# A change to a kernel

A Trainium2 kernel in raw Bass. Each change is traced through the code before it is run; then its result is given, and at the end why.

## The inputs

From the reference program:

~~~python
D_MODEL = 1024
BATCH = 1
SEQ = 512
DEPTH = 2
HEAD_DIM = 64
D_CONV = 512
D_LRU = 512
N_CONV_GROUPS = D_CONV // HEAD_DIM
N_LRU_HEADS = D_LRU // HEAD_DIM
D_MIX = D_CONV + D_LRU
D_IN = 3 * D_CONV + 2 * D_LRU
CONV_A_WIDTH = 3
CONV_B_WIDTH = 4
LRU_C = 8.0
D_FF = 3072
N_EXPERTS = 8
TOP_K = 2
D_FF_EXPERT = 3584
MOE_BLOCK = 128
N_DENSE = (DEPTH + 1) // 2
N_MOE = DEPTH // 2
EPS = 1e-6
kernel_name = "hymba_conv_rglru_moe_trunk"
_drawn_inputs = setup_inputs
def setup_inputs(seed: int = 0) -> dict:
    key = jax.random.key(seed)
    ks = jax.random.split(key, 24)
    f32 = jnp.float32
    def nrm(k, shape, fan_in):
        return jax.random.normal(k, shape, f32) * (fan_in ** -0.5)
    def gain(k, shape):
        return 1.0 + 0.05 * jax.random.normal(k, shape, f32)
    def small(k, shape):
        return 0.02 * jax.random.normal(k, shape, f32)
    u = jax.random.uniform(ks[10], (DEPTH, D_LRU), f32, 0.9, 0.999)
    s_root = u ** (1.0 / LRU_C)
    lam = jnp.log(s_root) - jnp.log1p(-s_root)
    return {
        "x": jax.random.normal(ks[0], (BATCH, SEQ, D_MODEL), f32),
        "norm_mix_g": gain(ks[1], (DEPTH, D_MODEL)),
        "w_in": nrm(ks[2], (DEPTH, D_MODEL, D_IN), D_MODEL),
        "conv_a_w": nrm(ks[3], (DEPTH, CONV_A_WIDTH, D_CONV), CONV_A_WIDTH),
        "conv_a_b": small(ks[4], (DEPTH, D_CONV)),
        "conv_b_w": nrm(ks[5], (DEPTH, CONV_B_WIDTH, D_LRU), CONV_B_WIDTH),
        "conv_b_b": small(ks[6], (DEPTH, D_LRU)),
        "lru_w_r": nrm(ks[7], (DEPTH, N_LRU_HEADS, HEAD_DIM, HEAD_DIM), HEAD_DIM),
        "lru_b_r": small(ks[8], (DEPTH, D_LRU)),
        "lru_w_i": nrm(ks[9], (DEPTH, N_LRU_HEADS, HEAD_DIM, HEAD_DIM), HEAD_DIM),
        "lru_b_i": small(ks[11], (DEPTH, D_LRU)),
        "lru_lambda": lam,
        "mix_out_g": gain(ks[12], (DEPTH, D_MIX)),
        "w_out": nrm(ks[13], (DEPTH, D_MIX, D_MODEL), D_MIX),
        "norm_ffn_g": gain(ks[14], (DEPTH, D_MODEL)),
        "ffn_w1": nrm(ks[15], (N_DENSE, D_MODEL, D_FF), D_MODEL),
        "ffn_w3": nrm(ks[16], (N_DENSE, D_MODEL, D_FF), D_MODEL),
        "ffn_w2": nrm(ks[17], (N_DENSE, D_FF, D_MODEL), D_FF),
        "router_w": nrm(ks[18], (N_MOE, D_MODEL, N_EXPERTS), D_MODEL),
        "expert_w1": nrm(ks[19], (N_MOE, N_EXPERTS, D_MODEL, D_FF_EXPERT), D_MODEL),
        "expert_w3": nrm(ks[20], (N_MOE, N_EXPERTS, D_MODEL, D_FF_EXPERT), D_MODEL),
        "expert_w2": nrm(ks[21], (N_MOE, N_EXPERTS, D_FF_EXPERT, D_MODEL), D_FF_EXPERT),
        "final_g": gain(ks[22], (D_MODEL,)),
    }
def setup_inputs(seed=0):
    import zlib
    import numpy as np
    out = dict(_drawn_inputs(seed))
    spreads = {}
    factors = {'lru_b_r': 4.31, 'lru_b_i': 5.647}
    for name, (base, spread) in spreads.items():
        noise = np.random.default_rng([zlib.crc32(name.encode()), seed]).standard_normal(out[name].shape)
        drawn = base * np.exp(spread * noise) if base else spread * noise
        out[name] = __import__('jax').numpy.asarray(drawn.astype(out[name].dtype))
    for name, factor in factors.items():
        out[name] = (out[name] * factor).astype(out[name].dtype)
    return out
~~~

## The kernel

This version passes the check below. Parts that the changes do not touch are left out, as marked.

~~~python
from contextlib import ExitStack
import concourse.bass as bass
from concourse import mybir
P = 128
F32 = mybir.dt.float32
F32R = mybir.dt.float32r
U32 = mybir.dt.uint32
I32 = mybir.dt.int32
ALU = mybir.AluOpType
ACT = mybir.ActivationFunctionType
AX = mybir.AxisListType.X
D = 1024
T = 512
KD = D // P
TB = T // P
# ... lines 16 to 18 left out
E = 8
# ... lines 20 to 22 left out
MIX_UNITS = 14
# ... lines 24 to 27 left out
WIN = 192
# ... lines 29 to 32 left out
LEAD = 5
MORE = (2 * T - 1) // WIN
DEEP = (T - 1) // WIN
VIS = E + MORE + 1
F0 = 2
FFN_BASE = MIX_UNITS
MIX1_BASE = FFN_BASE + 2 * 3 * FFN_G
MOE_BASE = MIX1_BASE + MIX_UNITS
# ... lines 41 to 46 left out
def build_program(nc, x, norm_mix_g, w_in, conv_a_w, conv_a_b, conv_b_w, conv_b_b, lru_w_r, lru_b_r,
                  lru_w_i, lru_b_i, lru_lambda, mix_out_g, w_out, norm_ffn_g, ffn_w1, ffn_w3, ffn_w2,
                  router_w, expert_w1, expert_w3, expert_w2, final_g, out):
    with ExitStack() as ctx:
# ... lines 51 to 57 left out
        XN = sb("XN", [P, 2, KD, T], F32R)
        RES = sb("RES", [P, TB, D], F32)
        OV = sb("OV", [P, 8192], F32)
        hid = sb("hid", [P, 2, 2 * HALF], F32R)
        ident = sb("ident", [P, P], F32)
# ... lines 63 to 67 left out
        RW = sb("RW", [P, KD, 2 * E], F32R)
# ... lines 69 to 71 left out
        addr = sb("addr", [P, 2, TB], U32)
        tok = sb("tok", [P, TB], U32)
        lists = sb("lists", [P, 2, VIS], U32)
        idx = sb("idx", [P, 2], U32)
        sizes = sb("sizes", [1, E], I32)
        table = sb("table", [1, 8], I32)
        PS = ctx.enter_context(nc.psum_tensor("PS", [P, 8, 512], F32))
        mhalf, eps1, tiny, warm = (small[:, i:i + 1] for i in range(4))
        Y = OV[:, 0:4096].rearrange("p (t n) -> p t n", t=KD)
        xc = OV[:, 4096:5120].rearrange("p (c n) -> p c n", c=2)
        sq = OV[:, 5632:6656].rearrange("p (c n) -> p c n", c=2)
        tT, tq, tS, tu = (OV[:, 5120 + 512 * i:5632 + 512 * i] for i in range(4))
        BD = OV[:, 7168:8192].rearrange("p (g j n) -> p g j n", g=2, j=JT)
        xt = OV[:, 0:2048].rearrange("p (b n) -> p b n", b=2)
        junk = OV[:, 2048:4096].rearrange("p (b n) -> p b n", b=2)
        gB = OV[:, 4096:5120]
        prow = OV[:, 5120:5248]
        XF = XN.rearrange("p a k n -> p (a k n)")
# ... lines 90 to 92 left out
        c1, s1, sl, c3, hm = (OV[:, 512 * i:512 * i + 512].rearrange("p (b n) -> p b n", b=2) for i in range(5))
        gath = OV[:, 2560:4608].rearrange("p (b n) -> p b n", b=2)
        yt = OV[:, 4608:6656].rearrange("p (b n) -> p b n", b=2)
        c1c = OV[:, 0:2048].rearrange("p (b n) -> p b n", b=2)
        sA, hM, sE, hE, tE = (OV[:, GROUP * i:GROUP * i + GROUP] for i in range(5))
        gF = OV[:, 7168:8192]
        rt = [OV[:, 6656 + 32 * i:6688 + 32 * i] for i in range(16)]
        r3 = [v.rearrange("p (b e) -> p b e", b=TB) for v in rt]
        eio = r3[15]
        vec = rt[14]
        m1, i1, m2, i2, gd, zero8 = (vec[:, a:b] for a, b in ((0, 4), (4, 8), (8, 12), (12, 16), (16, 20), (24, 32)))
        extra, cum, cumx, cbase = (rt[12][:, 8 * i:8 * i + 8] for i in range(4))
# ... lines 105 to 110 stand in the diff
        x_tok = nc.dram_tensor("x_tok", [T, D], F32)
        y_rows = nc.dram_tensor("y_rows", [VIS * WIN, D], F32)
        l_rows = nc.dram_tensor("l_rows", [WIN * VIS, 1], U32)
        names = """x0 x1 x2 x3 raw00 raw01 raw10 raw11 raw20 raw21 prm_in bd_in gB0_in gB_in gF_in rw_in
          const_ok bd_zero step prm_T prm_ok lam_exp sp_ok rw_hi rw_ok warm_up
          ss_done mean_done rs_done xt_done xT_done xhi_done xlo_done x_stored
          hi_done lo_done z_done xc_ready gr_used gc_used xa_used gate_done tr_done ti_done T_done S_done
          yout_done sq_done stat_done rt_done yn_done yhi_done ylo_done wout_done res_done
# ... lines 119 to 125 stand in the diff
            return v.rearrange("(k p) n -> p k n", p=P)
        win_v = [lanes(w_in[l]) for l in range(LAYERS)]
        wout_v = [lanes(w_out[l]) for l in range(LAYERS)]
# ... lines 129 to 133 left out
        done_at = {t: i for i, t in enumerate(Y_TILES[0] + Y_TILES[1])}
        def half(h):
            return slice(h * UNIT // 2, (h + 1) * UNIT // 2)
# ... lines 137 to 148 left out
        def first_windows(eng, visit):
            eng.wait_ge(s["sizes_ok"], 1)
            with eng.Fori(0, E) as v:
                c = eng.value_load(sizes[0:1, bass.ds(v, 1)], min_val=0, max_val=1)
# ... lines 153 to 156 left out
        def further_windows(eng, visit, *args):
            eng.wait_ge(s["table_ok"], 1)
            n_more = eng.value_load(table[0:1, 7:8], min_val=0, max_val=MORE)
            with eng.Fori(0, MORE) as j:
                with eng.If(j < n_more):
                    visit(j + E, *args)
# ... lines 163 to 166 left out
        def _(sp):
# ... lines 168 to 212 left out
            sp.wait_ge(s["table_ok"], 1)
# ... lines 214 to 229 left out
        def _(act):
# ... lines 231 to 245 left out
            def split(u0, du, q, halves=(0, 1)):
                r = u0 % RAW
                for h in halves:
                    act.wait_ge(s[f"raw{r}{h}"], q * 16 + 16 * (u0 // RAW + 1))
                    act.activation(whi[:, u0 % CONV, half(h)], raw[:, r, half(h)],
                                   ACT.Copy).then_inc(s["hi_done"], 1)
# ... lines 252 to 259 left out
            def x_hi(n):
# ... lines 261 to 263 left out
                act.activation(XN[:, 0, :, b * P:(b + 1) * P], src, ACT.Copy).then_inc(s["xhi_done"], 1)
# ... lines 265 to 298 left out
            def y_hi(l, t):
                act.wait_ge(s["yn_done"], 8 * l + done_at[t] + 1)
                act.activation(XN[:, 0, t, :], Y[:, t, :], ACT.Copy).then_inc(s["yhi_done"], 1)
            def mixer(l):
                for jj in range(2):
# ... lines 304 to 316 left out
                    act.activation(Y[:, 2 * jj:2 * jj + 2, :], PS[:, b:b + 2, :],
                                   ACT.Copy).then_inc(s["gc_used"], 1)
# ... lines 319 to 336 left out
            def hidden(u0, du, q, f0, df, n):
# ... lines 338 to 341 left out
                for i in range(4):
                    b, f = i % 2, f0 + i
                    act.wait_ge(s["w1_done"], df + (f + 1))
                    act.activation(c1[:, b, 0:n], PS[:, b, n:2 * n], ACT.Copy).then_inc(s["c1_done"], 1)
# ... lines 346 to 349 left out
                    act.activation(c3[:, b, 0:n], PS[:, 2 + b, n:2 * n], ACT.Copy).then_inc(s["c3_done"], 1)
# ... lines 351 to 353 left out
                    act.activation(hid[:, b, 0:n], hm[:, b, 0:n], ACT.Copy).then_inc(s["hh_done"], 1)
                    ahead(i, 2)
            def x_split(i):
                act.wait_ge(s["gT_done"], i * 2 + 1)
                for b in range(2):
                    act.activation(XH[:, 4 * b:4 * b + 4, :], PS[:, b, :].rearrange("p (k n) -> p k n", n=P),
                                   ACT.Copy).then_inc(s["ghi_done"], 1)
            def x_split_ext(i):
                act.wait_ge(s["gT_done"], i * 2 + 2)
                act.activation(XE[:, :, 0:EXT], e_T[:, :, 0:EXT], ACT.Copy).then_inc(s["ghi_done"], 1)
# ... lines 364 to 368 left out
            def silu(i, g, n, ext):
# ... lines 370 to 372 left out
                if ext:
                    act.activation(tE[0:EXT], PS[EXT:2 * EXT, 1, :], ACT.Copy).then_inc(s["e_up"], 1)
# ... lines 375 to 379 left out
            def gate_ext(i, g, n):
                act.wait_ge(s["unit_used"], i * UNITS + g * 6 + (CONV + n))
                act.activation(tE[0:EXT], PS[EXT:2 * EXT, 3, :], ACT.Copy).then_inc(s["e_gate"], 1)
# ... lines 383 to 388 left out
            def visit(i, ext):
# ... lines 390 to 417 left out
                if ext:
                    act.activation(yt[0:EXT, 1, :].rearrange("p (a n) -> p a n", a=2), PS[EXT:2 * EXT, 6:8, :],
                                   ACT.Copy).then_inc(s["y_part"], 1)
                else:
                    act.sem_inc(s["y_part"], 1)
                act.activation(yt[:, 0, :].rearrange("p (a n) -> p a n", a=2), PS[:, 4:6, :],
                               ACT.Copy).then_inc(s["y_evac"], 1)
                x_split_ext(i + 1)
                m_split(i, g, 9, 10)
            for l in range(LAYERS):
                if l:
                    act.wait_ge(s["zero_out"], 1)
# ... lines 430 to 432 left out
                if l == 0:
                    act.wait_ge(s["rw_in"], 16)
                    act.activation(RW[:, :, 0:E], praw, ACT.Copy).then_inc(s["rw_hi"], 1)
# ... lines 436 to 438 left out
                mixer(l)
                nxt = (FFN_BASE, MOE_BASE)[l]
                for i in range(2):
# ... lines 442 to 447 stand in the diff
                    act.activation(warm, mhalf, ACT.Silu).then_inc(s["warm_up"], 1)
# ... lines 449 to 457 stand in the diff
            act.activation(warm, mhalf, ACT.Silu).then_inc(s["warm_up"], 1)
            x_split(0)
# ... lines 460 to 466 left out
        def _(dve):
# ... lines 468 to 472 left out
            def step(ins):
                steps[0] += 1
                ins.then_inc(s["step"], 1)
                dve.wait_ge(s["step"], steps[0])
            def split(u0, du, halves=(0, 1)):
                w = u0 % CONV
                for h in halves:
                    dve.wait_ge(s["hi_done"], du * 2 + (2 * u0 + h + 1))
                    dve.tensor_tensor(wlo[:, w, half(h)], raw[:, u0 % RAW, half(h)], whi[:, w, half(h)].bitcast(F32),
                                      ALU.subtract).then_inc(s["lo_done"], 1)
            def mix_split(l, i):
                mix_gate(dve, l, i)
                split(base_of[l] + i, 0)
            def mean(n):
                dve.wait_ge(s["ss_done"], n + 1)
                dve.tensor_scalar(SM[:, 20 + n:21 + n], SM[:, n:n + 1], 1.0 / D, EPS, ALU.mult,
                                  ALU.add).then_inc(s["mean_done"], 1)
            def x_lo(n):
# ... lines 491 to 493 left out
                cols = slice(b * P, (b + 1) * P)
                dve.tensor_tensor(XN[:, 1, :, cols], src, XN[:, 0, :, cols].bitcast(F32),
                                  ALU.subtract).then_inc(s["xlo_done"], 1)
            def norm(q, add):
                for b in range(TB):
# ... lines 499 to 504 left out
                    if b >= 2:
                        dve.wait_ge(s["xT_done"], n - 1)
                        if q == 3:
                            dve.wait_ge(s["x_stored"], 16 * (b - 1))
                    dve.wait_ge(s["rs_done"], n + 1)
                    dve.scalar_tensor_tensor(xt[:, b % 2, :], RES[:, b, :], SM[:, 40 + n:41 + n], gB, ALU.mult,
                                             ALU.mult).then_inc(s["xt_done"], 1)
# ... lines 512 to 527 left out
            def lru(l, jj, c):
# ... lines 529 to 540 left out
                dve.tensor_tensor(Y[:, t, :], tS, Y[:, t, :], ALU.mult).then_inc(s["yout_done"], 1)
            def pair_norm(l, p):
                dve.wait_ge(s["rt_done"], 4 * l + p + 1)
                step(dve.reciprocal(PS[:, 6:8, :], PS[:, 6:8, :]))
                for c in range(2):
                    t = Y_TILES[p // 2][2 * (p % 2) + c]
                    g = C_MG + 8 * l + t
                    dve.scalar_tensor_tensor(Y[:, t, :], Y[:, t, :], prm[:, g:g + 1], PS[:, 6 + c, :], ALU.mult,
                                             ALU.mult).then_inc(s["yn_done"], 1)
# ... lines 550 to 553 left out
            def mixer(l):
                for jj in range(2):
# ... lines 556 to 585 left out
                    dve.tensor_tensor(Y[:, 2 * jj:2 * jj + 2, :], Y[:, 2 * jj:2 * jj + 2, :], PS[:, b:b + 2, :],
                                      ALU.mult).then_inc(s["yout_done"], 2)
# ... lines 588 to 598 left out
            def add_mixer(l):
                def add(b):
                    dve.wait_ge(s["wout_done"], TB * l + b + 1)
                    p = 2 * (b % 2)
                    dve.tensor_tensor(RES[:, b, :].rearrange("p (a n) -> p a n", a=2),
                                      RES[:, b, :].rearrange("p (a n) -> p a n", a=2), PS[:, p:p + 2, :],
                                      ALU.add).then_inc(s["res_done"], 1)
                return add
            def hidden(u0, du, f0, df, n):
# ... lines 608 to 611 left out
                for i in range(4):
# ... lines 613 to 622 left out
                    dve.tensor_tensor(hm[:, b, 0:n], hm[:, b, 0:n], sl[:, b, 0:n],
                                      ALU.mult).then_inc(s["hm_done"], 1)
# ... lines 625 to 702 left out
            def constants():
                dve.wait_ge(s["rw_hi"], 1)
                dve.tensor_tensor(RW[:, :, E:2 * E], praw, RW[:, :, 0:E].bitcast(F32),
                                  ALU.subtract).then_inc(s["rw_ok"], 1)
                step(dve.tensor_scalar(prm2[:, 0:16], prm[:, C_BR:C_BR + 16], 0.5, None, ALU.mult))
                step(dve.tensor_scalar(lamw[:, 16:24], lam, -2.0, 0.0, ALU.mult, ALU.max))
# ... lines 709 to 712 left out
                step(dve.tensor_tensor(sx, ye, r, ALU.mult))
                step(dve.tensor_tensor(s2, sx, sx, ALU.mult))
                step(dve.tensor_scalar(pl, s2, 1.0 / 17, None, ALU.mult))
                for k in range(15, 1, -2):
                    step(dve.scalar_tensor_tensor(pl, pl, 1.0 / k, s2, ALU.add, ALU.mult))
                step(dve.scalar_tensor_tensor(pl, pl, 1.0, sx, ALU.add, ALU.mult))
                dve.scalar_tensor_tensor(prm2[:, C_SP2:C_SP2 + 8], pl, 4.0, lamw[:, 16:24], ALU.mult,
# ... lines 720 to 723 left out
            dve.scalar_tensor_tensor(lamw[:, 0:8], lam, -1.0, lam, ALU.mult, ALU.max).then_inc(s["prm_ok"], 1)
            for l in range(LAYERS):
# ... lines 726 to 729 left out
                    constants()
                mixer(l)
                nxt = (FFN_BASE, MOE_BASE)[l]
# ... lines 733 to 741 stand in the diff
                        dve.wait_ge(s["w2_done"], F0 + (h + 1) * 2 * FFN_G)
                        for c in range(2):
                            r = RES[:, 2 * h + c, :].rearrange("p (a n) -> p a n", a=2)
                            dve.tensor_tensor(r, r, PS[:, 4 + 2 * c:6 + 2 * c, :],
                                              ALU.add).then_inc(s["y_evac"], 1)
            def each(v):
# ... lines 748 to 757 stand in the diff
                step(dve.scalar_tensor_tensor(eq, eio, -float(E), eq, ALU.add, ALU.mult))
                step(dve.tensor_reduce(i, eq, AX, ALU.min))
                step(dve.scalar_tensor_tensor(mask, eio, -float(E), each(i), ALU.add, ALU.is_equal))
            pick(L, m1, i1, k1)
            step(dve.tensor_scalar(L2, k1, -2.0, 1.0, ALU.mult, ALU.add))
            step(dve.scalar_tensor_tensor(L2, L2, BIG, L, ALU.mult, ALU.min))
            pick(L2, m2, i2, k2)
            sel0 = pre[:, 0:E]
            pre3 = pre.rearrange("p (b e) -> p b e", e=E)
            step(dve.tensor_tensor(r3[10], k1, k2, ALU.add))
            step(dve.memset(sel0, 0.0))
            for b in range(TB):
                ins = dve.tensor_tensor(pre3[:, b + 1, :], pre3[:, b, :], r3[10][:, b, :], ALU.add)
                if b < TB - 1:
                    step(ins)
            ins.then_inc(s["sel_ok"], 1)
            dve.wait_ge(s["sel_ok"], 1)
            dve.tensor_tensor(gd, m2, m1, ALU.subtract).then_inc(s["gd_ok"], 1)
            step(dve.memset(zero8, 0.0))
            step(dve.memset(yt[0:WIN - P, 1, :], 0.0))
            dve.wait_ge(s["pos_done"], 1)
            step(dve.tensor_copy(pos, PS[:, 1, 0:40]))
# ... lines 780 to 788 stand in the diff
            step(dve.tensor_tensor_scan(cum, extra, zero8, 0.0, ALU.add, ALU.add))
            step(dve.tensor_tensor(cumx, cum, extra, ALU.subtract))
            step(dve.tensor_scalar(cumx, cumx, float(E - 1), None, ALU.add))
            step(dve.tensor_tensor(cbase, cumx, r3[15][:, 0, :], ALU.subtract))
            w1m = eq
            step(dve.tensor_scalar(w1m, rank, float(WIN), None, ALU.is_ge))
            step(dve.tensor_copy(wn, w1m))
            for d in range(2, DEEP + 1):
                step(dve.scalar_tensor_tensor(wn, rank, float(WIN * d), wn, ALU.is_ge, ALU.add))
            step(dve.tensor_tensor(ad, wn, every(cbase), ALU.add))
            step(dve.tensor_tensor(ad, ad, w1m, ALU.mult))
            step(dve.tensor_tensor(ad, ad, eio, ALU.add))
            step(dve.scalar_tensor_tensor(wn, wn, -float(WIN), rank, ALU.mult, ALU.add))
            step(dve.scalar_tensor_tensor(ad, wn, float(VIS), ad, ALU.mult, ALU.add))
            for n, k in enumerate((k1, k2)):
                step(dve.tensor_tensor(eq, ad, k, ALU.mult))
                step(dve.tensor_reduce((i1, i2)[n], eq, AX, ALU.add))
                ins = dve.tensor_copy(addr[:, n, :], (i1, i2)[n])
                if n == 0:
                    step(ins)
            ins.then_inc(s["addr_ok"], 1)
            step(dve.memset(m1, 0.0))
            ev = rt[0]
            for j in range(MORE + 1):
                step(dve.tensor_scalar(eq[:, 0, :], cum, float(j), None, ALU.is_le))
                step(dve.tensor_reduce(ev[:, j:j + 1], eq[:, 0, :], AX, ALU.add))
            step(dve.tensor_scalar(ev[:, 0:MORE + 1], ev[:, 0:MORE + 1], float(E - 1), None, ALU.min))
            step(dve.tensor_copy(ev[:, 7:8], cum[:, E - 1:E]))
            if MORE + 1 < 7:
                step(dve.memset(ev[:, MORE + 1:7], 0.0))
            dve.tensor_copy(table[:, :], ev[0:1, 0:8]).then_inc(s["table_ok"], 1)
            dve.wait_ge(s["gate_exp"], 1)
# ... lines 821 to 828 stand in the diff
            dve.wait_ge(s["lo_done"], n_more * (2 * UNITS) + 2 * (MOE_BASE + E * UNITS + LEAD))
            dve.sem_inc(s["stream_end"], 1)
            dve.wait_ge(s["gF_in"], 16)
            for b in range(TB + 1):
                if b < TB:
                    g1, g2 = (raw[:, b % RAW, D * i:D * i + D] for i in range(2))
                    dve.wait_ge(s[f"fin{b}"], 32)
                    step(dve.scalar_tensor_tensor(RES[:, b, :], g1, gates[:, 0, b:b + 1], RES[:, b, :], ALU.mult,
                                                  ALU.add))
                    dve.scalar_tensor_tensor(RES[:, b, :], g2, gates[:, 1, b:b + 1], RES[:, b, :], ALU.mult,
                                             ALU.add).then_inc(s["fin_acc"], 1)
                    mean(4 * TB + b)
                if b:
                    n = 4 * TB + b - 1
                    dve.wait_ge(s["rs_done"], n + 1)
                    dve.scalar_tensor_tensor(RES[:, b - 1, :], RES[:, b - 1, :], SM[:, 40 + n:41 + n], gF, ALU.mult,
                                             ALU.mult).then_inc(s["fin_ready"], 1)
        @block.gpsimd
        def _(pool):
# ... lines 848 to 852 left out
            def gate_weights(l):
                for n, w in enumerate((lru_w_r, lru_w_i)):
# ... lines 855 to 861 left out
            made(pool.memset(ident[:, :], 0.0))
# ... lines 863 to 869 left out
            made(pool.memset(lists[:, :, :], 0))
            made(pool.iota(tok[:, :], pattern=[[P, TB]], base=0, channel_multiplier=1))
            pool.wait_ge(s["bd_zero"], k[0])
            made(pool.affine_select(out=ident[:, :], in_=ident[:, :], compare_op=ALU.not_equal, fill=1.0, base=0,
                                    pattern=[[-1, P]], channel_multiplier=1))
            made(pool.affine_select(out=tri[:, :], in_=tri[:, :], compare_op=ALU.is_gt, fill=0.0, base=0,
                                    pattern=[[1, P]], channel_multiplier=-1))
# ... lines 877 to 881 left out
            pool.sem_inc(s["const_ok"], 1)
# ... lines 883 to 890 left out
            pool.memset(gath[:, 0, :], 0.0).then_inc(s["list_zero"], 1)
            pool.wait_ge(s["list_zero"], 1)
            y_v = y_rows[:, :].rearrange("(s v) n -> s v n", v=VIS)
            l_v = l_rows[:, :].rearrange("(s v) one -> s (v one)", v=VIS)
            blocks = ((0, P), (P, WIN))
            zeros = gath[:, 0:1, :].broadcast_to([P, VIS - E, D])
            pool.dma_start(y_v[0:P, E:VIS, :], zeros).then_inc(s["y_stored"], 16)
            pool.dma_start(y_v[P:WIN, E:VIS, :], zeros[0:WIN - P]).then_inc(s["list_out"], 16)
            for a, b in blocks:
                pool.dma_start(l_v[a:b, :], gath[0:b - a, 0, 0:VIS].bitcast(U32)).then_inc(s["list_out"], 16)
# ... lines 901 to 905 left out
            pool.wait_ge(s["list_out"], 48)
            pool.sem_inc(s["zero_out"], 1)
# ... lines 908 to 910 left out
            pool.dma_start(gF, final_g.partition_broadcast(P)).then_inc(s["gF_in"], 16)
            pool.wait_ge(s["yout_done"], 14)
            gain(3, norm_ffn_g[1])
# ... lines 914 to 919 stand in the diff
                if b:
                    if b >= 2:
# ... lines 922 to 946 stand in the diff
                                            bass.IndirectOffsetOnAxis(idx[0:b - a, n:n + 1], 0)
                                            ).then_inc(s["gath_in"], 16)
            def visit(i):
                gather(i + 1)
                held(s["y_evac"], i * 2 + 6)
                for n, (a, b) in enumerate(blocks):
                    pool.dma_start(y_v[a:b, bass.ds(i, 1), :].rearrange("s v n -> s (v n)"),
# ... lines 954 to 960 stand in the diff
            pool.wait_ge(s["stream_end"], 1)
            for b in range(TB):
                if b >= RAW:
                    pool.wait_ge(s["fin_acc"], b - RAW + 1)
                for n in range(2):
                    pool.indirect_dma_start(raw[:, b % RAW, D * n:D * n + D], None, y_rows[:, :],
                                            bass.IndirectOffsetOnAxis(addr[:, n, b:b + 1], 0)
# ... lines 968 to 971 left out
        def _(pe):
# ... lines 973 to 975 left out
            def mm(out_, lhsT, rhs, start, stop):
                return pe.matmul(out_, lhsT, rhs, start=start, stop=stop, skip_group_check=True)
            def x_T(q, b):
                n = q * TB + b
                if b >= 2:
                    pe.wait_ge(s["xlo_done"], n - 1)
# ... lines 982 to 990 left out
                for k in range(KD):
                    ins = pe.transpose(PS[:, 4 + 2 * (b % 2) + k // 4, (k % 4) * P:(k % 4 + 1) * P],
                                       xt[:, b % 2, k * P:(k + 1) * P], ident[:, :])
                ins.then_inc(s["xT_done"], 1)
            def z_tile(l, i, c):
                w = (base_of[l] + i) % CONV
                o = PS[:, bank(i) + c, :]
                for k in range(KD):
                    a = slice(k * 256 + c * P, k * 256 + c * P + P)
                    mm(o, whi[:, w, a], XN[:, 0, k, :], k == 0, False)
                    mm(o, whi[:, w, a], XN[:, 1, k, :], False, False)
                    ins = mm(o, wlo[:, w, a], XN[:, 0, k, :], False, k == KD - 1)
# ... lines 1003 to 1015 left out
            def gate_mm(l, jj, c):
# ... lines 1017 to 1023 left out
                mm(PS[:, 4, :], BD[:, 0, j, :], xc[:, c, :], True, True)
                mm(PS[:, 5, :], BD[:, 1, j, :], xc[:, c, :], True, True).then_inc(s["gate_done"], 1)
            def stat(l, p):
                pe.wait_ge(s["sq_done"], 4 * l + p + 1)
                if p:
                    pe.wait_ge(s["yn_done"], 8 * l + 2 * p)
# ... lines 1030 to 1035 stand in the diff
                pe.wait_ge(s["xlo_done"], 8 * l + 4)
                for i in range(10):
                    z_waits(l, i)
# ... lines 1039 to 1048 left out
                for b, places in ((0, range(6)), (1, range(6)), (0, (6, 7)), (1, (6, 7)), (2, range(8)), (3, range(8))):
                    if places[0] == 0:
# ... lines 1051 to 1054 left out
                        else:
                            pe.wait_ge(s["res_done"], 4 * l + b - 1)
                    cols = slice(b * P, b * P + P)
                    for pos in places:
                        t = OUT_TILES[pos]
                        if b == 0:
                            if pos == 2:
                                stat(l, 3)
                            pe.wait_ge(s["ylo_done"], 8 * l + pos + 1)
                            pe.wait_ge(s["lo_done"], 2 * (base_of[l] + 10 + pos // 2 + 1))
                        w = (base_of[l] + 10 + pos // 2) % CONV
                        for xs, ws in ((0, whi), (0, wlo), (1, whi)):
                            for h in range(2):
                                a = (pos % 2) * D + h * 512
                                ins = mm(PS[:, 2 * (b % 2) + h, :], XN[:, xs, t, cols], ws[:, w, a:a + 512],
                                         pos == 0 and xs == 0 and ws is whi, pos == 7 and xs == 1)
                    if places[-1] == 7:
                        ins.then_inc(s["wout_done"], 1)
# ... lines 1073 to 1079 stand in the diff
                    u = u0 + 3 * (t // 2) + part
                    if b == 0:
                        pe.wait_ge(s["lo_done"], du * 2 + 2 * (u + 1))
# ... lines 1083 to 1085 left out
                    for k in range(KD):
                        a = slice(k * 256 + b * P, k * 256 + b * P + P)
                        mm(PS[:, bk, 0:2 * n], whi[:, w, a], XN[:, :, k, xo:xo + n], k == 0, False)
                        ins = mm(PS[:, bk, 0:n], wlo[:, w, a], XN[:, 0, k, xo:xo + n], False, k == KD - 1)
                    ins.then_inc(s[done], 1)
            def down(u0, du, f0, df, t, blocks, first, last):
# ... lines 1092 to 1097 left out
                for n, (lo, hi) in enumerate(blocks):
                    for xs, ws in ((0, whi), (0, wlo), (1, whi)):
                        for h in range(2):
                            a = b * D + h * 512
                            ins = mm(PS[:, 4 + 2 * n + h, :], hid[:, b, xs * HALF + lo:xs * HALF + hi], ws[:, w, a:a + 512],
                                     first and xs == 0 and ws is whi, last and xs == 1)
                ins.then_inc(s["w2_done"], 1)
            def channel_mixer(u0, du, f0, df, tiles, n, xo, free, between=None, early=None):
                blocks = ((0, P), (P, n)) if n > P else ((0, P),)
# ... lines 1107 to 1110 left out
                if early:
                    pe.wait_ge(s["xlo_done"], 8)
                if free is not None:
                    pe.wait_ge(s["y_evac"], free)
                down(u0, du, f0, df, 0, blocks, True, False)
                loops = (tiles - 4) // 4
                with pe.Fori(0, loops) as it:
                    for d in range(2, 6):
                        up(u0, it * 6 + du, f0, it * 4 + df, d, n, xo)
                        down(u0, it * 6 + du, f0, it * 4 + df, d - 1, blocks, False, False)
                for t in range(4 * loops + 2, tiles):
                    up(u0, du, f0, df, t, n, xo)
                    down(u0, du, f0, df, t - 1, blocks, False, False)
                if between:
                    between()
                down(u0, du, f0, df, tiles - 1, blocks, False, True)
            def gT(i):
                pe.wait_ge(s["gath_in"], i * 32 + 32)
                pe.wait_ge(s["a_free"], i * GROUPS + 1)
                for k in range(KD):
                    ins = pe.transpose(PS[:, k // 4, (k % 4) * P:(k % 4 + 1) * P], gath[:, 0, k * P:(k + 1) * P],
                                       ident[:, :])
# ... lines 1133 to 1159 left out
            def m_down(i, g, n0, first, last, ext):
                for q in range(2):
                    u = MOE_BASE + n0 + q
                    w = u % CONV
                    for j in range(2):
                        pe.wait_ge(s["lo_done"], i * (2 * UNITS) + g * 12 + (2 * u + j + 1))
                        t = 2 * q + j
                        ts = slice(t * P, (t + 1) * P)
                        opens, closes = first and t == 0, last and t == 3
                        for hs, ws in ((hidH, whi), (hidH, wlo), (hidL, whi)):
                            for h in range(2):
                                a = j * D + h * GROUP
                                ins = mm(PS[:, 4 + h, :], hs[:, ts], ws[:, w, a:a + GROUP],
                                         opens and hs is hidH and ws is whi, closes and hs is hidL)
                        if ext:
                            for ws in (whi, wlo):
                                for h in range(2):
                                    a = j * D + h * GROUP
                                    ins = mm(PS[:, 6 + h, :], hidE[:, ts], ws[:, w, a:a + GROUP],
                                             opens and ws is whi, closes and ws is wlo)
                    ins.then_inc(s["unit_used"], 1)
            def m_T(i, g, ext):
                pe.wait_ge(s["h_done"], i * GROUPS + g + 2)
                for t in range(4):
                    ins = pe.transpose(PS[:, 2, t * P:(t + 1) * P], hM[:, t * P:(t + 1) * P], ident[:, :])
                if ext:
                    for t in range(4):
                        ins = pe.transpose(PS[:, 3, t * P:(t + 1) * P], hE[:, t * P:(t + 1) * P], ident[:, :])
                ins.then_inc(s["T_ready"], 1)
            def m_group(i, g, ext, first):
# ... lines 1190 to 1193 left out
                if first:
                    pe.wait_ge(s["y_evac"], i * 2 + 4)
                m_down(i, g, 2, first, False, ext)
# ... lines 1197 to 1211 left out
            pe.wait_ge(s["const_ok"], 1)
            pe.transpose(PS[:, 4, 0:C_END], prow[0:C_END, :], ident[0:C_END, 0:C_END]).then_inc(s["prm_T"], 1)
            mixer(0)
            pe.wait_ge(s["xlo_done"], 6)
            pe.wait_ge(s["res_done"], 4)
            for h in range(2):
# ... lines 1218 to 1236 stand in the diff
            further_windows(pe, visit, True)
_INS = ["x", "norm_mix_g", "w_in", "conv_a_w", "conv_a_b", "conv_b_w", "conv_b_b", "lru_w_r", "lru_b_r",
        "lru_w_i", "lru_b_i", "lru_lambda", "mix_out_g", "w_out", "norm_ffn_g", "ffn_w1", "ffn_w3", "ffn_w2",
# ... lines 1240 to 1254 left out
~~~

## The check

Each version is built for the chip and then run in the instruction-level simulator with its race detector on. The run must end, and the outputs must be finite and agree with the reference within bounds. A version can fail by a data race, a semaphore race, a deadlock, NaN or inf, wrong values, a read of memory that it has not written, or a refusal by the build. The simulator fills memory that was never written with NaN and refuses most reads of bytes that still belong to an earlier tile.

## Change 1, to the kernel above

~~~diff
--- before.py
+++ after.py
@@ -105,6 +105,9 @@
         pre = OV[:, 6848:6888]
         pos = OV[:, 6912:6952]
         lamw = OV[:, 6656:6784]
+        LT = OV[:, 5632:6144]
+        S0 = OV[:, 4608:5376].rearrange("p (b n) -> p b n", b=TB)
+        slots, tokf = OV[:, 5376:5376 + WIN], OV[:, 5568:5568 + TB]
         praw = OV[:, 5248:5312].rearrange("p (k e) -> p k e", k=KD)
         e_T = PS[:, 2:4, :].rearrange("p a (k n) -> p (a k) n", n=P)
         h_T = PS[:, 3, :].rearrange("p (t n) -> p t n", n=P)
@@ -119,7 +122,7 @@
           w1_done w3_done w2_done c1_done s1_done sl_done c3_done s3_done hm_done hh_done hl_done
           unit_used a_free h_done T_ready hid_hi hid_ok e_up e_sum e_gate e_lin
           y_part y_evac gath_in gT_done ghi_done glo_done y_stored
-          log_done log_sb gd_ok gate_exp sel_ok pos_done addr_ok list_zero zero_out list_out lists_in idx_ok turns sizes_ok table_ok
+          log_done log_sb log_T first_sel first_list gd_ok gate_exp sel_ok pos_done addr_ok list_zero zero_out list_out lists_in idx_ok turns sizes_ok table_ok
           stream_end fin0 fin1 fin2 fin3 fin_acc fin_ready out_done""".split()
         s = {n: sem(n) for n in names}
         def lanes(v):
@@ -442,6 +445,10 @@
                     split(nxt + i, 0, 0)
                 norm(2 * l + 1, lambda b: (s["res_done"], l * TB + b + 1))
                 act.wait_ge(s["wout_done"], TB * (l + 1))
+                if l:
+                    for a, b in ((0, TB - 1), (TB - 1, TB)):
+                        act.wait_ge(s["log_done"], b)
+                        act.activation(LT[0:E, a * P:b * P], PS[0:E, 0, a * P:b * P], ACT.Copy).then_inc(s["log_sb"], 1)
                 for i in range(2, 3 if l == 0 else LEAD):
                     split(nxt + i, 0, 0)
                 if l == 0:
@@ -449,9 +456,6 @@
                     for h in range(2):
                         with act.Fori(0, FFN_G // 2) as g:
                             hidden(FFN_BASE + 3 + h * 3 * FFN_G, g * 6, g * 2, F0 + h * 2 * FFN_G, g * 4, HALF)
-            act.wait_ge(s["log_done"], 1)
-            act.activation(r3[0], PS[:, 0, 0:64].rearrange("p (b e) -> p b e", b=TB)[:, :, E:2 * E],
-                           ACT.Copy).then_inc(s["log_sb"], 1)
             act.wait_ge(s["gd_ok"], 1)
             act.activation(gates[:, 1, :], gd, ACT.Exp).then_inc(s["gate_exp"], 1)
             act.wait_ge(s["warm_up"], 1)
@@ -733,9 +737,8 @@
                 for i in range(2):
                     split(nxt + i, 0)
                 norm(2 * l + 1, add_mixer(l))
-                for i in range(2, 3 if l == 0 else LEAD):
-                    split(nxt + i, 0)
                 if l == 0:
+                    split(nxt + 2, 0)
                     for h in range(2):
                         with dve.Fori(0, FFN_G // 2) as g:
                             hidden(FFN_BASE + 3 + h * 3 * FFN_G, g * 6, F0 + h * 2 * FFN_G, g * 4, HALF)
@@ -748,10 +751,10 @@
                 return v.unsqueeze(2).broadcast_to([P, TB, E])
             def every(v):
                 return v.unsqueeze(1).broadcast_to([P, TB, E])
-            L, eq, k1, L2, k2 = r3[1], r3[2], r3[3], r3[4], r3[5]
-            dve.wait_ge(s["log_sb"], 1)
-            dve.wait_ge(s["const_ok"], 2)
-            step(dve.tensor_tensor(L, PS[:, 0, 0:64].rearrange("p (b e) -> p b e", b=TB)[:, :, 0:E], r3[0], ALU.add))
+            L = PS[:, 2, 0:TB * E].rearrange("p (b e) -> p b e", b=TB)
+            eq, k1, L2, k2 = r3[2], r3[3], r3[4], r3[5]
+            dve.wait_ge(s["log_T"], 1)
+            dve.wait_ge(s["const_ok"], 4)
             def pick(v, m, i, mask):
                 step(dve.tensor_reduce(m, v, AX, ALU.max))
                 step(dve.tensor_tensor(eq, v, each(m), ALU.is_equal))
@@ -780,9 +783,16 @@
             rank = pos[:, 0:32].rearrange("p (b e) -> p b e", b=TB)
             count = pos[:, 32:40]
             wn, ad = r3[11], r3[13]
+            for b in range(TB):
+                ins = dve.tensor_scalar(S0[:, b, :], slots, pos[:, E * b:E * b + 1], r3[10][:, b, 0:1],
+                                        ALU.is_equal, ALU.mult)
+            ins.then_inc(s["first_sel"], 1)
             step(dve.tensor_scalar(cum, count, float(P), None, ALU.is_gt))
             dve.tensor_copy(sizes[:, :], cum[0:1, :]).then_inc(s["sizes_ok"], 1)
             dve.wait_ge(s["sizes_ok"], 1)
+            dve.wait_ge(s["first_list"], 1)
+            dve.tensor_copy(idx[:, 0:1], PS[:, 3, 0:1])
+            dve.tensor_copy(idx[0:WIN - P, 1:2], PS[0:WIN - P, 3, 1:2]).then_inc(s["idx_ok"], 1)
             step(dve.tensor_scalar(extra, count, float(WIN), None, ALU.is_gt))
             for d in range(2, DEEP + 1):
                 step(dve.scalar_tensor_tensor(extra, count, float(WIN * d), extra, ALU.is_gt, ALU.add))
@@ -821,8 +831,11 @@
             step(dve.tensor_scalar(gates[:, 0, :], gates[:, 1, :], 1.0, None, ALU.add))
             step(dve.reciprocal(gates[:, 0, :], gates[:, 0, :]))
             step(dve.tensor_tensor(gates[:, 1, :], gates[:, 1, :], gates[:, 0, :], ALU.mult))
+            split(MOE_BASE + 2, 0)
             x_split(0)
             x_split_ext(0)
+            for i in range(3, LEAD):
+                split(MOE_BASE + i, 0)
             first_windows(dve, visit)
             further_windows(dve, visit, True)
             n_more = dve.value_load(table[0:1, 7:8], min_val=0, max_val=MORE)
@@ -914,6 +927,10 @@
             pool.wait_ge(s["yout_done"], 16)
             pool.iota(eio, pattern=[[0, TB], [1, E]], base=0, channel_multiplier=0,
                       allow_small_or_imprecise_dtypes=True).then_inc(s["const_ok"], 1)
+            pool.iota(slots, pattern=[[1, WIN]], base=0, channel_multiplier=0,
+                      allow_small_or_imprecise_dtypes=True).then_inc(s["const_ok"], 1)
+            pool.iota(tokf, pattern=[[P, TB]], base=0, channel_multiplier=1,
+                      allow_small_or_imprecise_dtypes=True).then_inc(s["const_ok"], 1)
             for b in range(TB + 1):
                 if b < TB:
                     rsqrt(3 * TB + b)
@@ -922,25 +939,14 @@
                         pool.wait_ge(s["x_stored"], 16 * (b - 1))
                     pool.wait_ge(s["xt_done"], 3 * TB + b)
                     pool.dma_start(x_tok[(b - 1) * P:b * P, :], xt[:, (b - 1) % 2, :]).then_inc(s["x_stored"], 16)
-            pool.wait_ge(s["addr_ok"], 1)
-            for n in range(2):
-                for b in range(TB):
-                    pool.indirect_dma_start(l_rows[:, :], bass.IndirectOffsetOnAxis(addr[:, n, b:b + 1], 0),
-                                            tok[:, b:b + 1], None).then_inc(s["list_out"], 16)
-            pool.wait_ge(s["list_out"], 48 + 16 * 2 * TB)
-            for n, (a, b) in enumerate(blocks):
-                pool.dma_start(lists[0:b - a, n, :], l_v[a:b, :]).then_inc(s["lists_in"], 16)
-            pool.wait_ge(s["lists_in"], 32)
-            pool.wait_ge(s["x_stored"], 16 * TB)
             def held(semaphore, value):
                 pool.wait_ge(semaphore, value)
                 pool.sem_inc(s["turns"], 1)
             def gather(v, first=False):
                 if not first:
                     held(s["gT_done"], v * 2)
-                pool.tensor_copy(idx[:, :], lists[:, :, 0] if first else
-                                 lists[:, :, bass.ds(v, 1)].rearrange("p b one -> p (b one)")
-                                 ).then_inc(s["idx_ok"], 1)
+                    pool.tensor_copy(idx[:, :], lists[:, :, bass.ds(v, 1)].rearrange("p b one -> p (b one)")
+                                     ).then_inc(s["idx_ok"], 1)
                 held(s["idx_ok"], 1 if first else v + 1)
                 for n, (a, b) in enumerate(blocks):
                     pool.indirect_dma_start(gath[0:b - a, n, :], None, x_tok[:, :],
@@ -954,7 +960,17 @@
                                    yt[0:b - a, n, :]).then_inc(s["y_stored"], 16)
                 held(s["y_stored"], i * 32 + 48)
                 held(s["gath_in"], i * 32 + 64)
+            pool.wait_ge(s["x_stored"], 16 * TB)
             gather(0, first=True)
+            pool.wait_ge(s["addr_ok"], 1)
+            for n in range(2):
+                for b in range(TB):
+                    pool.indirect_dma_start(l_rows[:, :], bass.IndirectOffsetOnAxis(addr[:, n, b:b + 1], 0),
+                                            tok[:, b:b + 1], None).then_inc(s["list_out"], 16)
+            pool.wait_ge(s["list_out"], 48 + 16 * 2 * TB)
+            for n, (a, b) in enumerate(blocks):
+                pool.dma_start(lists[0:b - a, n, :], l_v[a:b, :]).then_inc(s["lists_in"], 16)
+            pool.wait_ge(s["lists_in"], 32)
             with pool.Fori(0, E) as v:
                 visit(v)
             further_windows(pool, visit)
@@ -1030,6 +1046,14 @@
                 for c in range(2):
                     ins = mm(PS[:, 6 + c, :], groups[:, :], sq[:, c, :], True, True)
                 ins.then_inc(s["stat_done"], 1)
+            def router(b):
+                pe.wait_ge(s["xlo_done"], 3 * TB + b + 1)
+                cols = slice(b * P, b * P + P)
+                for k in range(KD):
+                    mm(PS[0:E, 0, cols], RW[:, k, 0:E], XN[:, 0, k, cols], k == 0, False)
+                    mm(PS[0:E, 0, cols], RW[:, k, E:2 * E], XN[:, 0, k, cols], False, False)
+                    ins = mm(PS[0:E, 0, cols], RW[:, k, 0:E], XN[:, 1, k, cols], False, k == KD - 1)
+                ins.then_inc(s["log_done"], 1)
             def mixer(l):
                 for b in range(TB):
                     x_T(2 * l, b)
@@ -1073,7 +1097,13 @@
                         if b:
                             x_T(2 * l + 1, b - 1)
                 if l:
+                    pe.wait_ge(s["rw_ok"], 1)
+                    pe.wait_ge(s["res_done"], 2 * TB - 1)
+                    router(0)
+                    router(1)
                     x_T(2 * l + 1, TB - 1)
+                    router(2)
+                    router(3)
             def up(u0, du, f0, df, t, n, xo):
                 b = t % 2
                 for part, done, free in ((0, "w1_done", "s1_done"), (1, "w3_done", "s3_done")):
@@ -1218,19 +1248,21 @@
                 channel_mixer(FFN_BASE + h * 3 * FFN_G, 0, F0 + h * 2 * FFN_G, 0, 2 * FFN_G, HALF, h * HALF,
                               2 * h if h else None, early=None if h else lambda: x_T(1, TB - 1))
             mixer(1)
-            pe.wait_ge(s["rw_ok"], 1)
-            pe.wait_ge(s["xlo_done"], 16)
-            pe.wait_ge(s["res_done"], 8)
+            pe.wait_ge(s["res_done"], 2 * TB)
             for b in range(TB):
-                c = 2 * E * b
-                for k in range(KD):
-                    mm(PS[:, 0, c:c + 2 * E], XN[:, 0, k, b * P:(b + 1) * P], RW[:, k, :], k == 0, False)
-                    ins = mm(PS[:, 0, c:c + E], XN[:, 1, k, b * P:(b + 1) * P], RW[:, k, 0:E], False, k == KD - 1)
-            ins.then_inc(s["log_done"], 1)
+                pe.wait_ge(s["log_sb"], 1 if b < TB - 1 else 2)
+                ins = pe.transpose(PS[:, 2, E * b:E * b + E], LT[0:E, b * P:b * P + P], ident[0:E, 0:E])
+            ins.then_inc(s["log_T"], 1)
             pe.wait_ge(s["sel_ok"], 1)
             mm(PS[:, 1, 0:32], tri[:, :], rt[10], True, False)
             mm(PS[:, 1, 0:32], ones[:, :], pre[:, 0:32], False, True)
             mm(PS[:, 1, 32:40], ones[:, :], pre[:, 32:40], True, True).then_inc(s["pos_done"], 1)
+            pe.wait_ge(s["first_sel"], 1)
+            for b in range(TB):
+                mm(PS[:, 3, 0:1], S0[:, b, 0:P], tokf[:, b:b + 1], b == 0, b == TB - 1)
+            for b in range(TB):
+                ins = mm(PS[0:WIN - P, 3, 1:2], S0[:, b, P:WIN], tokf[:, b:b + 1], b == 0, b == TB - 1)
+            ins.then_inc(s["first_list"], 1)
             gT(0)
             gT_ext(0)
             first_windows(pe, visit)
~~~

### Trace

1. Hunks in order.
- Views: `LT` (OV 5632:6144), `S0` (4608:5376), `slots` (5376:5568), `tokf` (5568:5572).
- Semaphores `log_T`, `first_sel`, `first_list`.
- ACT: for l=1, two copies of PSUM bank 0, partitions 0:8, into `LT`. The old `r3[0]` copy goes.
- DVE: splits 2..4 of the MoE move later. `L` becomes PSUM bank 2. `const_ok` is awaited at 4. `S0` is built, and `idx` is written from bank 3.
- Pool: two more iotas; first gather before the list scatter; `idx` for visit 0 no longer comes from Pool.
- PE: `router(b)` with transposed output [8,128] in bank 0, transposes into bank 2, one-hot products into bank 3.

2. Router values. `mm(PS[0:E, 0, cols], RW[:, k, 0:E], XN[:, 0, k, cols]` gives RWᵀ·XN, shape 8 by 128. Three products per k cover hi·hi, lo·hi and hi·lo, the same set as before. b=0 writes columns 0:128, b=2 256:384, b=3 384:512. Each group opens with start at k=0, which clears the bank's written bits, but groups run one after another on PE and each is complete by then. `XN` block b is waited for by `xlo_done` 13, 14, 15, 16. `rw_ok` covers RW.

3. Is bank 0 free of the out-projection? In layer 1, b=0 and b=2 use banks 0 and 1. The wait is `res_done` at 2*TB-1 = 7, so b=2 has been added by DVE. Block 3 in banks 2 and 3 is still being read, but the router does not touch those. `x_T(3, 3)` writes banks 6 and 7. Clean.

4. ACT evacuation. The loop runs twice: (a,b)=(0,3) waits `log_done` 3 and reads `PS[0:E, 0, 0:384]`; (3,4) waits for 4 and reads 384:512. Bytes are complete at each read. What keeps PE out of bank 0 during the first read? After `router(2)` raises `log_done` to 3, PE goes to `router(3)`, whose only wait is `pe.wait_ge(s["xlo_done"], 3 * TB + b + 1)` = 16. That count comes from DVE, fed by `x_hi(15)`, which ACT has issued before this copy. No `log_sb` wait stands before `router(3)`; the first one is in the later transpose loop. Hence the ACT read of columns 0:384 and 24 PE matmuls into columns 384:512 are unordered. Both are in bank 0, partitions 0:8, so quadrant 0. The Trainium skill's PSUM page says that two engines on one bank and quadrant at once collide even at disjoint columns. The copy's 384 elements and 24 matmuls of 128 columns can overlap if `xlo_done` 16 arrives near the end of `router(2)`. The bytes do not overlap, so only a bank-level rule catches this.

5. Transposes. PE waits `res_done` 8, so bank 2 is free of the last add. b=0..2 need `log_sb` 1 and b=3 needs 2, matching the two copies. Input `LT[0:E, 128 cols]` with `ident[0:E, 0:E]` yields [128,8] at 8b, and `L` views 0:32 as (b,e). DVE waits `log_T` 1. Each DVE op that uses `L` has only one PSUM tensor input. Legal and ordered.

6. `LT` lifetime. It overlays `sq` and `tq`. `stat(l, 3)` reads `sq` on PE before the out-projection finishes, and the copy follows `log_done`. The memset of `yt[0:WIN - P, 1, :]` (5632:6656) overwrites partitions 0:8 of `LT`, but DVE reaches it after `log_T`, when all transposes are finished. Closed.

7. `S0`, `slots`, `tokf` lifetimes. `S0` covers the upper half of `gB`, whose printed reader is DVE's own norm, earlier on DVE and with DVE's own `step` waits in between. `slots` and `tokf` lie in `tT`; Pool writes them after `yout_done` 16, when all eight layer-1 tiles are out. The full list of `tT` users is left out and is not guessed at. `const_ok` goes 1, then 2, 3, 4 by the three iotas, and DVE waits 4 before building `S0`; PE sees `tokf` through `first_sel`. Later `yt` writes come after PE's one-hot products in PE order.

8. One-hot values. `tensor_scalar(..., pos[:, E*b], r3[10][:, b, 0:1], is_equal, mult)` selects slot == rank of expert 0, masked by selection. For b=0 `tokf` is p, for b=3 it is 384+p. Slots 0..127 give bank 3 column 0; 128..191 give column 1 on partitions 0:64. Unfilled slots sum to zero, which equals the zeroed list. Ranks of 192 or more match nothing. Integers below 512 are exact in fp32. The second group's start clears bits only after the first group is complete.

9. `idx`. DVE writes column 0 and rows 0:64 of column 1; the gathers read exactly those. The one increment sits on the second copy, and the VectorE queue is strict FIFO. PE cannot overwrite bank 3 first: `gT(0)` waits `gath_in` 32, which needs `idx_ok` 1. For `gather(1)` Pool's copy raises 1 to 2 after `gT_done` 2; for `gather(8)` the wait is 9. Increments are serial.

10. Earlier gather. `gath` (2560:4608) overlays `junk` and part of `gB`, whose norm use ended before DVE's `idx_ok`; it stops where `S0` begins. `x_stored` 64 precedes it. The scatter still waits `addr_ok`, and `lists_in` 32 precedes the first `visit`.

11. Deadlock? Splits MOE+0 and +1 stay early on DVE. With three raw slots (names `raw0*`..`raw2*`), ACT's splits +2, +3, +4 need slots freed by MOE-1, +0, +1, so ACT reaches `gate_exp` without the late splits. DVE then does +2, x_split, +3, +4 before its windows. PE raises `first_list` before `gT(0)`, and DVE raises `first_sel` before waiting for it. SP's body is left out, but no printed cycle appears.

12. Weighing. Values, shapes and ordering of bytes hold. The one fault is step 4: ACT's first read of bank 0 against `router(3)`'s writes, same bank and quadrant, no semaphore between. It is met before anything else in the routing. If the detector goes by bytes alone, the version would pass, with the early `idx` handoff, closed by `idx_ok`, as its riskiest access. The forecast is a PSUM bank conflict.

Verdict before the run: it fails with a data race (chance of passing: 45 in 100).

### Result

The version failed with a data race.

~~~text
PsumBankConflict: PSUM bank conflict (core 0): PE WRITE(PS) and the earlier Activation READ(PS) both use PSUM bank 0, partitions 0-31, and nothing orders them: the earlier instruction is Activation instruction #514 and engine PE is only synchronized with Activation instructions through #513.
Prior Instruction I-1308 : ACT Activation wait:S[log_done]>=3 out=[dt.float32@OV_set+5632:[[8192, 8], [1, 384]]] in=[dt.float32@PS_set:[[4096, 8], [1, 384]], 0, 1, 0] func=ActivationFunctionType.Copy  update:S[log_sb]++1
Current Instruction I-6990 :  PE Matmult wait:S[xlo_done]>=16 out=[dt.float32@PS_set+384:[[4096, 8], [1, 128]]] in=[dt.float32r@XN_set+384:[[8192, 128], [1, 128]], dt.float32r@RW_set:[[128, 128], [1, 8]]] start_tensor_calc=True stop_tensor_calc=False tile_size=(128, 32) tile_position=(0, 0) 
~~~

## Trying a fix

Step 4 found this. I-1308 is the ACT copy of `PS[0:E, 0, 0:384]` behind `log_done` 3, and I-6990 is the first matmul of `router(3)`, waiting only on `xlo_done` 16. PE needs `log_sb` 1 before it writes bank 0 again.

~~~diff
--- before.py
+++ after.py
@@ -1104,4 +1104,5 @@
                     x_T(2 * l + 1, TB - 1)
                     router(2)
+                    pe.wait_ge(s["log_sb"], 1)
                     router(3)
             def up(u0, du, f0, df, t, n, xo):
~~~

`router(3)` now starts after the first copy, and the second copy already waits for `log_done` 4, so PE and ACT alternate on bank 0. The first copy needs only `log_done` 3 and `wout_done` 8, both raised before the new wait, and `x_hi(15)` comes before it on ACT, so no cycle arises. The remaining risk is a fault that this one hid: the overlays of `slots` and `tokf`, or the `idx` handoff. Those look ordered in the printed lines. Chance of passing: 79 in 100.

The patched version passed the check.

The run confirms that waiting for `log_sb` 1 before `router(3)` orders this bank 0 pair, and no second fault showed; the patched version was not run on a chip. The patch cures the fault but gives up the first copy's overlap with `router(3)`. Block 3 in bank 1, already freed by `res_done` 7, would keep it. The forecast's "look ordered in the printed lines" rests partly on left-out users of `tT`, and its place for `x_hi(15)` on ACT rests on the left-out body of ACT's `norm`.

## Why change 1 failed

The rule is bank by quadrant, not bytes: the Trainium skill's PSUM page gives it for TensorE writes against ScalarE reads, and the check applies it.

The kernel before the change raised `log_done` once, after all four blocks, so ACT read only a finished bank.

A chip would be harmed if the two overlap in time: that page measured such pairs, disjoint columns included, with an error and mostly wrong read data (this kernel not run there).

The trace in hindsight. The forecast was right, and step 4 decided it. Its 384 elements and 24 matmuls recount correctly.

Its condition, "if `xlo_done` 16 arrives near the end of `router(2)`", is too narrow: a count that arrived earlier lets `router(3)` follow at once.

The result settles the doubt in step 12, "If the detector goes by bytes alone, the version would pass": the detector goes by bank and partitions. Step 7 on `tT` and step 11 on the raw slots and SP rested on left-out lines; the patched version keeps the printed code there and passed.

To carry over. When an evacuation of PSUM is split so that its first part starts before the last matmul group, check that the remaining groups write another bank or quadrant, or wait for that read; disjoint columns do not separate PE from ScalarE or VectorE.
